# A change to a kernel

A Trainium2 kernel in Tile. Each change is traced through the code before it is run; then its result is given, and at the end why.

## The inputs

From the reference program:

~~~python
D_MODEL = 1024
BATCH = 1
SEQ = 256
DEPTH = 2
N_HEADS = 16
HEAD_DIM = D_MODEL // N_HEADS
N_KV_GROUPS = 4
HEADS_PER_GROUP = N_HEADS // N_KV_GROUPS
N_BRANCH = 3
CMP_LEN = 32
CMP_STRIDE = 16
CMP_HIDDEN = 4 * HEAD_DIM
SLC_LEN = 64
SLC_TOP_N = 16
WINDOW = 512
Q_BLOCK = 64
D_FF = 2816
CONV_WIDTH = 3
RMS_EPS = 1e-6
NEG_INF = -1e30
FORCE_SCORE = 1e30
kernel_name = "yoco_shortconv_nsa_macaron_trunk"
_drawn_inputs = setup_inputs
def setup_inputs(seed: int = 0) -> dict:
    key = jax.random.key(seed)
    ks = jax.random.split(key, 20)
    f32 = jnp.float32
    D = D_MODEL
    n_a = DEPTH // 2
    n_b = DEPTH - n_a
    kv_cols = N_BRANCH * 2 * N_KV_GROUPS * HEAD_DIM
    def dense(k, shape, fan_in):
        return jax.random.normal(k, shape, f32) * fan_in ** -0.5
    def small(k, shape, s):
        return jax.random.normal(k, shape, f32) * s
    return {
        "x": jax.random.normal(ks[0], (BATCH, SEQ, D), f32),
        "c": jax.random.normal(ks[1], (BATCH, D), f32),
        "ada_w": dense(ks[2], (DEPTH, D, 9 * D), D),
        "ada_b": small(ks[3], (DEPTH, 9 * D), 0.01),
        "norm_g": 1.0 + small(ks[4], (DEPTH, 3, 2, D), 0.05),
        "ffn_w_in": dense(ks[5], (DEPTH, 2, D, 2 * D_FF), D),
        "ffn_w_out": dense(ks[6], (DEPTH, 2, D_FF, D), D_FF),
        "a_w_in": dense(ks[7], (n_a, D, 3 * D), D),
        "a_conv": dense(ks[8], (n_a, CONV_WIDTH, D), CONV_WIDTH),
        "a_w_out": dense(ks[9], (n_a, D, D), D),
        "kv_norm_g": 1.0 + small(ks[10], (D,), 0.05),
        "kv_ada_w": dense(ks[11], (D, 2 * D), D),
        "kv_ada_b": small(ks[12], (2 * D,), 0.01),
        "kv_w": dense(ks[13], (D, kv_cols), D),
        "cmp_pos": small(ks[14], (2, CMP_LEN, HEAD_DIM), 0.1),
        "cmp_w1": dense(ks[15], (2, CMP_LEN * HEAD_DIM, CMP_HIDDEN), CMP_LEN * HEAD_DIM),
        "cmp_w2": dense(ks[16], (2, CMP_HIDDEN, HEAD_DIM), CMP_HIDDEN),
        "b_w_in": dense(ks[17], (n_b, D, N_HEADS * HEAD_DIM + N_BRANCH * N_HEADS), D),
        "b_w_out": dense(ks[18], (n_b, N_HEADS * HEAD_DIM, D), N_HEADS * HEAD_DIM),
    }
def setup_inputs(seed=0):
    import zlib
    import numpy as np
    out = dict(_drawn_inputs(seed))
    spreads = {}
    factors = {'ada_b': 2.838, 'kv_norm_g': 3.079, 'kv_ada_b': 8.0, 'cmp_pos': 9.158}
    for name, (base, spread) in spreads.items():
        noise = np.random.default_rng([zlib.crc32(name.encode()), seed]).standard_normal(out[name].shape)
        drawn = base * np.exp(spread * noise) if base else spread * noise
        out[name] = jnp.asarray(drawn.astype(out[name].dtype))
    for name, factor in factors.items():
        out[name] = (out[name] * factor).astype(out[name].dtype)
    return out
~~~

## The kernel

This version passes the check below. Parts that the changes do not touch are left out, as marked.

~~~python
from contextlib import ExitStack
import numpy as np
import concourse.bass as bass
import concourse.tile as tile
from concourse import mybir
from concourse._compat import with_exitstack
F32 = mybir.dt.float32
F32R = mybir.dt.float32r
AF = mybir.ActivationFunctionType
OP = mybir.AluOpType
AX = mybir.AxisListType
D = 1024
S = 256
KC = 8
FC = 22
NH = 16
EPS = 1e-6
ADA = [(1, 0, 2), (4, 3, 5), (7, 6, 8), (19, 18, None), (10, 9, 11), (13, 12, 14), (16, 15, 17)]
# ... lines 19 to 25 stand in the diff
    G_HEAD = 0.8
    def __init__(self, ctx, tc, aps):
        self.tc, self.nc, self.a = tc, tc.nc, aps
        self.const = ctx.enter_context(tc.tile_pool(name="const", bufs=1))
        self.wp = ctx.enter_context(tc.tile_pool(name="wp", bufs=1))
# ... lines 31 to 43 stand in the diff
        return self.pool
# ... lines 45 to 98 stand in the diff
        self.n_dma = self.n_spl = 0
    def w_dma(self, upto):
        while self.n_dma < min(upto, len(self.plan)):
            src, keys, _, n = self.plan[self.n_dma]
            t = self.wp.tile([128, 2048], F32, name="raw", bufs=self.RAW)
            w = n * max(len(keys), 1)
            self.nc.sync.dma_start(t[:, :w], src)
            self.raw[self.n_dma] = t
            self.n_dma += 1
    def fwd(self, n, g=0.0):
# ... lines 109 to 121 left out
        for i, last, hi, lo, raw in todo:
# ... lines 123 to 152 left out
    def g_dma(self, upto):
        while self.n_gd < min(upto, len(self.g_order)):
            t = self.gp.tile([128, D], F32, name="graw", bufs=self.GEM)
            self.nc.sync.dma_start(t, self.a["ada"][self.n_gd])
            self.g_raw[self.n_gd] = t
            self.n_gd += 1
# ... lines 159 to 191 left out
    def pump(self, rate):
        self.credit += rate
        while self.credit >= 1:
            self.g_step()
            self.credit -= 1
    def bank(self, name="in"):
        return self.ps.tile([128, 512], F32, name=name, bufs=2)
    def mm3(self, out, xh, xl, wh, wl, start, stop):
        mm = self.nc.tensor.matmul
# ... lines 201 to 210 stand in the diff
                self.mm3(o, self.hx[:, k, 0, ts], self.hx[:, k, 1, ts], wh[:, sl], wl[:, sl], k == 0, k == KC - 1)
# ... lines 212 to 228 stand in the diff
        o = self.bank("tr")
        for i in range(n):
            self.nc.tensor.transpose(o[:, i * 128:i * 128 + 128], src[:, i * 128:i * 128 + 128], self.ident)
        return o[:, :n * 128].rearrange("p (n t) -> p n t", n=n)
    def hilo(self, h, src):
        self.nc.scalar.activation(h[0], src, AF.Copy)
        self.nc.vector.tensor_sub(h[1], src, h[0].bitcast(F32))
    def row_of(self, m):
        self.g_need(m)
        for c in range(2):
            o = self.bank("tr")
            for i in range(4):
                self.nc.tensor.transpose(o[:, i * 128:i * 128 + 128],
                                         self.mod[:, m, 4 * c + i:4 * c + i + 1].to_broadcast([128, 128]), self.ident)
            self.nc.scalar.activation(self.G[:, c * 512:c * 512 + 512], o, AF.Copy)
    def squares(self, src, name, c):
        nc = self.nc
# ... lines 246 to 252 stand in the diff
            add(s[:, 2:3], s[:, 0:1], self.eps)
            return None
# ... lines 255 to 320 stand in the diff
        return self.pool.tile([128, 2, 2, S], F32R, name="H", bufs=4)
    def evac_in(self, o):
        nc = self.nc
        sg = self.tmp.tile([128, 256], F32, name="sg")
        ht = self.tmp.tile([128, 256], F32, name="ht", bufs=4)
        nc.scalar.activation(sg, o[:, 0:256], AF.Silu)
        nc.vector.tensor_mul(ht, o[:, 256:512], sg)
        return ht
    def turn_in(self, ht, H, t):
        ts = slice(t * 128, t * 128 + 128)
        o = self.turned(ht, 2)
# ... lines 332 to 392 stand in the diff
            if p < 2:
                cs = self.tmp.tile([128, 256], F32, name="sg")
# ... lines 395 to 404 stand in the diff
                    if t:
                        for i in range(2):
                            k = 4 * q + 2 * p + i
                            y = y1[:, k, :]
                            nc.vector.tensor_scalar(y, v[:, i, 2:], self.cw[:, 2, k:k + 1], None, op0=OP.mult)
                            nc.vector.scalar_tensor_tensor(y, v[:, i, 1:1 + S], self.cw[:, 1, k:k + 1], y,
# ... lines 411 to 456 stand in the diff
        for u in range(2):
            wh, wl = self.unit(*name, u)
            for k in range(4 * u, 4 * u + 4):
                for c in range(2):
                    sl = slice((k % 4 * 2 + c) * 128, (k % 4 * 2 + c) * 128 + 128)
                    hh, hl = self.hx[:, k, 0, :], self.hx[:, k, 1, :]
# ... lines 463 to 533 stand in the diff
            for j in range(8):
                jj = i * 8 + j
# ... lines 536 to 544 stand in the diff
        for e in range(2):
            o = self.bank("tr")[:, :120].rearrange("p (i n) -> p i n", i=2)
            for i in range(2):
                nc.tensor.transpose(o[:, i, :], self.hid[e][:60, i * 128:i * 128 + 128], self.ident[:60, :60])
            t = self.pool.tile([128, 2, 60], F32, name="hT", bufs=2)
            nc.vector.tensor_copy(t, o)
            self.hT.append(t)
    def cmp_keys(self):
        nc = self.nc
        kp = self.bank("tr")[:, :60]
# ... lines 555 to 570 left out
    def cmp_values(self):
        nc = self.nc
        vp = self.bank("tr")[:, :128].rearrange("p (a d) -> p a d", a=2)
        for a in range(2):
            for i in range(2):
                nc.tensor.matmul(vp[:, a, :], self.rep[a][:, i].rearrange("p c n -> p (c n)"), self.w2[:, i, 128:192],
                                 start=a == 0 and i == 0, stop=a == 1 and i == 1, skip_group_check=True)
        for a in range(2):
            nc.vector.tensor_mul(self.BD[:, 4 * a:4 * a + 4].rearrange("p c (h d) -> p (c h) d", h=2),
                                 vp[:, a, None, :].to_broadcast([128, 8, 64]),
                                 self.rmask[:, :, None].to_broadcast([128, 8, 64]))
    def att_pool(self):
        nc = self.nc
# ... lines 584 to 601 stand in the diff
        wh, wl = self.unit("q1", i - 2, u)
        for k in range(4 * u, 4 * u + 4):
            for c in range(2):
                sl = slice((k % 4 * 2 + c) * 128, (k % 4 * 2 + c) * 128 + 128)
                self.mm3(self.qo[:, c, :], wh[:, sl], wl[:, sl], self.hx[:, k, 0, :], self.hx[:, k, 1, :],
# ... lines 607 to 622 left out
        nc.scalar.activation(gv, o, AF.Exp, scale=-1.0)
# ... lines 624 to 653 left out
        self.cp = sf
# ... lines 655 to 658 left out
    def heads(self):
# ... lines 660 to 662 left out
        zb = self.Z.rearrange("p k t -> p (k t)")
        st = {}
# ... lines 665 to 673 stand in the diff
            for br in range(2):
                mm(s0[:, br, :], self.Q[p, c, 0:128], self.KT[p, br, c // 4, 0:128], start=br == 0, stop=br == 1,
                   skip_group_check=True)
            st[i] = (s0, s1)
        p3 = ap.tile([128, 512], F32, name="p3")
        self.small = ap.tile([128, 3, S], F32, name="small")
        def p_of(i):
            if i % 4 < 2:
                p = zb[:, i % 4 * 768:i % 4 * 768 + 768]
                p0, p1 = p[:, 512:], p[:, :512]
            else:
                p0 = self.small[:, i % 2, :]
# ... lines 686 to 749 left out
        done = fin = None
        for i in range(NH):
# ... lines 752 to 771 left out
            if i and i % 2 == 0:
                done = pv(i // 2 - 1)
# ... lines 774 to 777 left out
            if i < 4 or 8 <= i < 10:
                self.fwd(1)
            if i > 3:
                self.pump(self.G_HEAD)
# ... lines 782 to 829 stand in the diff
        self.Z = c.tile([128, 2, D], F32, name="z")
        self.hx = c.tile([128, KC, 2, S], F32R, name="hx")
        self.G = c.tile([128, D], F32, name="g")
        self.sc = self.gp.tile([128, D], F32, name="sc")
        self.mod = c.tile([128, 20, 8], F32, name="mod")
# ... lines 835 to 837 left out
        self.ident = sm[:, 320:448]
        self.r, self.r2 = [None, None], [None, None]
# ... lines 840 to 845 left out
        def first_dma():
            k = len(wf)
            if k % 2 == 0:
                wf.append(self.wp.tile([128, 2048], F32, name="raw", bufs=self.RAW))
            else:
                wf.append(wf[-1])
# ... lines 852 to 858 stand in the diff
        self.kvg = sm[:, 256:264]
        self.cw = sm[:, 264:288].rearrange("p (t k) -> p t k", t=3)
# ... lines 861 to 864 left out
        one = c.tile([128, KC], F32, name="one")
        nc.vector.tensor_scalar(one, self.modb[:, 1, :], 1.0, None, op0=OP.add)
        for t in range(2):
            for h in range(2):
                self.r2[t] = self.squares(self.X[:, t, h * 512:h * 512 + 512], "x%d" % t, h)
# ... lines 870 to 880 stand in the diff
            self.g_step()
            v = self.mod[:, 1, k:k + 1]
            nc.vector.scalar_tensor_tensor(v, v, one[:, k:k + 1], self.ng[:, 0, 0, 0, k:k + 1], op0=OP.add, op1=OP.mult)
            v = self.mod[:, 0, k:k + 1]
            nc.vector.tensor_add(v, v, self.modb[:, 0, k:k + 1])
            if k < 5:
# ... lines 887 to 908 stand in the diff
                self.turn_in(ht[b, t], self.Hs[b], t)()
        return first
    def run(self):
        self.w_init()
# ... lines 913 to 943 stand in the diff
    ca = np.ascontiguousarray
    r["x"] = ca(f["x"][0].reshape(2, 128, D).transpose(1, 0, 2))
    r["c"] = ca(f["c"])
    ada = np.concatenate([f["ada_w"].transpose(0, 2, 1).reshape(18, D, D), f["kv_ada_w"].T.reshape(2, D, D)])
    ada = ada.reshape(20, KC, 128, D)
# ... lines 949 to 958 left out
    def cols512(w, parts):
        v = w.reshape(2, 4, 128, -1).transpose(0, 2, 1, 3)
        return ca(np.stack([np.concatenate([v[..., o:o + n] for o, n in p], -1) for p in parts])).reshape(len(parts), 2, 128, 2048)
    def cols256(w, pairs):
        v = w.reshape(KC, 128, -1).transpose(1, 0, 2)
        return ca(np.stack([np.concatenate([v[:, :, o:o + 128] for o in p], -1) for p in pairs])).reshape(len(pairs), 128, 2048)
# ... lines 965 to 973 left out
    cu = [((D + p * 256, 256), (2 * D + p * 256, 256)) for p in range(4)]
    bb = [((q * 512, 512),) for q in range(2)]
    r["cv"] = cols512(aw, [cu[0], cu[1], bb[0], cu[2], cu[3], bb[1]])
# ... lines 977 to 983 stand in the diff
    heads = [(2 * (c // 4) + h) * 4 + c % 4 for c in range(8) for h in range(2)]
    order = np.concatenate([np.arange(64) + 64 * h for h in heads])
    bw = f["b_w_in"][0]
    r["q0"] = cols512(bw[:, order], [((0, 512),)])[0]
# ... lines 988 to 993 left out
def consts(heads):
    big = 1e32
# ... lines 996 to 1023 left out
~~~

## The check

Each version is built for the chip and then run in the instruction-level simulator with its race detector on. The run must end, and the outputs must be finite and agree with the reference within bounds. A version can fail by a data race, a semaphore race, a deadlock, NaN or inf, wrong values, a read of memory that it has not written, or a refusal by the build. The simulator fills memory that was never written with NaN and refuses most reads of bytes that still belong to an earlier tile. Tile gives a tile its slot at its first write; tiles of one tag take their slots in the order in which the code first writes them, while other ready work may be reordered; a deadlock over slots is found when the kernel is built.

## Change 1, to the kernel above

~~~diff
--- before.py
+++ after.py
@@ -19,7 +19,7 @@
 class Trunk:
     RAW = 3
     UNITS = 6
-    GEM = 4
+    GEM = 3
     G_FFN = (1.2, 1.1, 1.0, 0.35)
     G_CONV = 0.75
     G_KV = 0.5
@@ -31,13 +31,10 @@
         self.tmp = ctx.enter_context(tc.tile_pool(name="tmp", bufs=2))
         self.ps = ctx.enter_context(tc.tile_pool(name="ps", bufs=1, space=bass.MemoryType.PSUM))
         self.gp = ctx.enter_context(tc.tile_pool(name="gp", bufs=1))
-        self.low = ctx.enter_context(ExitStack())
         self.big = ctx.enter_context(ExitStack())
-        self.lower("cp")
         ctx.enter_context(tc.manual_schedule())
-    def lower(self, name):
-        self.low.close()
-        self.pers = self.low.enter_context(self.tc.tile_pool(name=name, bufs=1))
+    def quarter(self):
+        return self.wp.tile([128, 1024], F32, name="quarter", bufs=5)
     def swap(self, name):
         self.big.close()
         self.pool = self.big.enter_context(self.tc.tile_pool(name=name, bufs=1))
@@ -45,54 +42,59 @@
     def w_init(self):
         a = self.a
         p = self.plan = []
-        def wi(n, b, pools="AA"):
-            for h in range(2):
-                p.append((a["wi"][n, b, h], [("wi", n, b, 2 * h + i) for i in range(2)], pools[h], 1024))
         def half(name, src, h, pool="A"):
             p.append((src, [(*name, 2 * h + i) for i in range(2)], pool, 1024))
+        def wi(n, b, h, pool="A"):
+            half(("wi", n, b), a["wi"][n, b, h], h, pool)
         def wo(n, b):
             p.append((a["wo"][n, b], [("wo", n, b, i) for i in range(2)], "B", 1024))
-        def ffn(n, b0):
-            for b in range(b0, 10):
-                half(("wi", n, b + 1), a["wi"][n, b + 1, 0], 0)
-                if b0:
-                    for q in ((0, 1) if b == b0 else (b - 1,)):
-                        wo(n, q)
-                elif b:
-                    wo(n, b - 1)
-                half(("wi", n, b + 1), a["wi"][n, b + 1, 1], 1)
+        def ffn(n, late, pools="AAAB"):
+            if not late:
+                for i in range(4):
+                    wi(n, i // 2, i % 2, pools[i])
+                if n == 1:
+                    wi(n, 2, 0)
+                    wo(n, 0)
+                else:
+                    wo(n, 0)
+                    wi(n, 2, 0)
+                wi(n, 2, 1)
+            for b in range(2, 10):
+                wi(n, b + 1, 0)
+                if late and b == 2:
+                    wo(n, 0)
+                wo(n, b - 1)
+                wi(n, b + 1, 1)
             wo(n, 9)
             wo(n, 10)
-        def cv(j, h):
-            half(("cv", j), a["cv"][j, h], h)
-        wi(0, 2)
-        ffn(0, 2)
-        cv(0, 0), cv(0, 1)
-        for j in range(1, 6):
+        def cv(j, h, pool="A"):
+            half(("cv", j), a["cv"][j, h], h, pool)
+        wi(0, 2, 0), wi(0, 2, 1)
+        ffn(0, True)
+        for j in range(6):
             cv(j, 0)
             if j in (3, 4):
                 half(("ao",), a["ao"][j - 3], j - 3, "B")
-            cv(j, 1)
+            cv(j, 1, "AB"[j == 1])
         half(("ao",), a["ao"][2], 2)
         half(("ao",), a["ao"][3], 3)
-        wi(1, 0, "AB")
-        ffn(1, 0)
+        ffn(1, False, "ABAB")
         for h in range(2):
             half(("vv",), a["vv"][h], h)
-        for i in range(4):
-            half(("kw", i), a["kw"][i], 0)
-        p.extend((a["w1"][i], [], None, 2048) for i in range(4))
-        wi(2, 0)
-        ffn(2, 0)
+        for h in range(2):
+            half(("kk",), a["kk"][h], h, "AB"[h])
+        for i in range(2):
+            half(("kw", i), a["kw"][i], 0, "B")
+        ffn(2, False)
         for h in range(2):
             half(("q0",), a["q0"][h], h)
         p.append((a["bg"], [("bg", 0)], "A", 384))
+        p.extend((a["w1"][i], [], None, 2048) for i in range(4))
         for i in range(2):
             half(("q1", i), a["q1"][i], 0)
         for i in range(4):
             half(("bo",), a["bo"][i], i, "AAAB"[i])
-        wi(3, 0, "BA")
-        ffn(3, 0)
+        ffn(3, False, "BAAB")
         self.units = [(i, u) for i, q in enumerate(p) for u in range(len(q[1]))]
         self.whole = [i for i, q in enumerate(p) if not q[1]]
         self.raw, self.spl = {}, {}
@@ -201,10 +203,10 @@
         mm(out, xh, wh, start=start, stop=False, skip_group_check=True)
         mm(out, xh, wl, start=False, stop=False, skip_group_check=True)
         mm(out, xl, wh, start=False, stop=stop, skip_group_check=True)
-    def prod(self, name, t):
-        o = self.bank()
+    def prod(self, name, t, o=None, us=range(4)):
+        o = o or self.bank()
         ts = slice(t * 128, t * 128 + 128)
-        for u in range(4):
+        for u in us:
             wh, wl = self.unit(*name, u)
             for k in (2 * u, 2 * u + 1):
                 sl = slice(k % 2 * 512, k % 2 * 512 + 512)
@@ -212,17 +214,19 @@
             if t:
                 self.spl.pop((*name, u))
         return o
-    def prod_out(self, t, rows, first, last, free=True):
+    def prod_out(self, t, rows, first, last, each=None):
         ts = slice(t * 128, t * 128 + 128)
         if first:
-            self.y[t] = self.ps.tile([128, D], F32, name="y", bufs=2)
+            self.y[t] = [self.ps.tile([128, 512], F32, name="y", bufs=4) for _ in range(2)]
         un = [self.unit(*key) for _, key in rows]
         for c in range(2):
             sl = slice(c * 512, c * 512 + 512)
             for i, (h, _) in enumerate(rows):
-                self.mm3(self.y[t][:, sl], h[:, 0, ts], h[:, 1, ts], un[i][0][:, sl], un[i][1][:, sl],
+                self.mm3(self.y[t][c], h[:, 0, ts], h[:, 1, ts], un[i][0][:, sl], un[i][1][:, sl],
                          first and i == 0, last and i == len(rows) - 1)
-        if t and free:
+            if each:
+                each(c)
+        if t:
             for _, key in rows:
                 self.spl.pop(key)
     def turned(self, src, n):
@@ -246,7 +250,7 @@
         if c == 0:
             self.st = {**getattr(self, "st", {}), name: self.tmp.tile([128, 4], F32, name="st" + name)}
         s = self.st[name]
-        nc.scalar.activation(self.tmp.tile([128, 512], F32, name="junk"), src, AF.Square, scale=1.0 / 32,
+        nc.scalar.activation(self.tmp.tile([128, 512], F32, name="junk", bufs=1), src, AF.Square, scale=1.0 / 32,
                              accum_out=s[:, c:c + 1])
         add = lambda o, x, y, op=OP.add: nc.gpsimd.tensor_tensor(o, x, y, op=op)
         if c == 0:
@@ -255,66 +259,75 @@
         add(s[:, 3:4], s[:, 2:3], s[:, 1:2])
         add(s[:, 2:3], s[:, 3:4], self.mhalf, OP.pow)
         return s[:, 2:3]
-    def post_y(self, t, c):
+    def mean_y(self, t, c):
+        self.r[t] = self.squares(self.y[t][c], "y%d" % t, c)
+    def gated(self, t, c):
         sl = slice(c * 512, c * 512 + 512)
-        y = self.y[t][:, sl]
-        self.r[t] = self.squares(y, "y%d" % t, c)
-        self.nc.vector.tensor_mul(self.Z[:, t, sl], y, self.G[:, sl])
-    def post_x(self, t, c, sq=True):
+        self.nc.vector.tensor_mul(self.Z[:, t, sl], self.y[t][c], self.G[:, sl])
+    def post_x(self, t, c):
         sl = slice(c * 512, c * 512 + 512)
         x = self.X[:, t, sl]
         self.nc.vector.scalar_tensor_tensor(x, self.Z[:, t, sl], self.r[t], x, op0=OP.mult, op1=OP.add)
-        if sq:
-            self.r2[t] = self.squares(x, "x%d" % t, c)
+    def mean_x(self, t, c):
+        self.r2[t] = self.squares(self.X[:, t, c * 512:c * 512 + 512], "x%d" % t, c)
     def normed(self, t, c):
         sl = slice(c * 512, c * 512 + 512)
         self.nc.vector.tensor_scalar(self.Z[:, t, sl], self.X[:, t, sl], self.r2[t], None, op0=OP.mult)
-    def h_of(self, k, p, ts, ma, mb, n=128):
-        nc = self.nc
-        a, b = self.mod[:, ma, k:k + 1], self.mod[:, mb, k:k + 1]
-        h = self.tmp.tile([128, n], F32, name="h32", bufs=4)
-        hi = self.hx[:, k, 0, ts]
-        if k % 2 or n > 128:
-            nc.scalar.activation(h, p, AF.Identity, bias=b, scale=a)
-            nc.scalar.activation(hi, h, AF.Copy)
-        else:
-            nc.scalar.activation(hi, p, AF.Identity, bias=b, scale=a)
-            nc.vector.tensor_scalar(h, p, a, b, op0=OP.mult, op1=OP.add)
-        nc.vector.tensor_sub(self.hx[:, k, 1, ts], h, hi.bitcast(F32))
-        return h
-    def h_half(self, t, c, ma, mb, between=()):
+    def h_turned(self, t):
+        return [self.turned(self.Z[:, t, c * 512:c * 512 + 512], 4) for c in range(2)]
+    def h_split(self, t, p, ma, mb, between={}):
+        nc = self.nc
         ts = slice(t * 128, t * 128 + 128)
-        o = self.turned(self.Z[:, t, c * 512:c * 512 + 512], 4)
-        def rest():
-            for i in range(4):
-                self.h_of(4 * c + i, o[:, i, :], ts, ma, mb)
-                if i < len(between):
-                    between[i]()
-        return rest
-    def turn_over(self, second, ma, mb, first_in, mid=None):
+        a, b = self.mod[:, ma, :], self.mod[:, mb, :]
+        hi, lo = self.hx[:, :, 0, ts], self.hx[:, :, 1, ts]
+        h = [self.tmp.tile([128, 4, 128], F32, name="h32") for _ in range(2)]
+        for k in range(4):
+            nc.scalar.activation(h[0][:, k, :], p[0][:, k, :], AF.Identity, bias=b[:, k:k + 1], scale=a[:, k:k + 1])
+            nc.scalar.activation(hi[:, k, :], h[0][:, k, :], AF.Copy)
+            if k == 0:
+                nc.vector.tensor_mul(h[1], p[1], a[:, 4:8, None].to_broadcast([128, 4, 128]))
+            nc.vector.tensor_sub(lo[:, k, :], h[0][:, k, :], hi[:, k, :].bitcast(F32))
+            if k == 0:
+                nc.vector.tensor_add(h[1], h[1], b[:, 4:8, None].to_broadcast([128, 4, 128]))
+            if k in between:
+                between[k]()
+        nc.scalar.activation(hi[:, 4:8, :], h[1], AF.Copy)
+        nc.vector.tensor_sub(lo[:, 4:8, :], h[1], hi[:, 4:8, :].bitcast(F32))
+    def turn_over(self, rows, ma, mb, first, mid=None, more=(1, 2)):
         self.g_need(ma)
         self.g_need(mb)
+        def each0(c):
+            if c == 0 and mid:
+                mid()
+            self.mean_y(0, c)
+            self.gated(0, c)
+        def each1(c):
+            if c == 0:
+                for i in range(2):
+                    self.post_x(0, i)
+                    self.mean_x(0, i)
+                self.gated(1, 0)
+                self.mean_y(1, 0)
+        self.prod_out(0, rows, False, True, each0)
+        self.prod_out(1, rows, False, True, each1)
+        self.normed(0, 0)
+        self.normed(0, 1)
+        self.mean_y(1, 1)
+        self.gated(1, 1)
         P = lambda f, *a: lambda: f(*a)
-        self.post_y(0, 0)
-        self.post_y(0, 1)
-        second()
-        self.post_x(0, 0)
-        self.post_x(0, 1)
-        self.post_y(1, 0)
-        self.normed(0, 0)
-        e0 = self.h_half(0, 0, ma, mb, [P(self.post_y, 1, 1), P(self.post_x, 1, 0), P(self.post_x, 1, 1)])
-        self.normed(0, 1)
-        e1 = self.h_half(0, 1, ma, mb, [P(self.normed, 1, 0), P(self.normed, 1, 1)])
-        e0()
-        e1()
-        b0 = first_in(0)
-        e0 = self.h_half(1, 0, ma, mb)
-        e1 = self.h_half(1, 1, ma, mb)
-        if mid:
-            mid(b0)
-        e0()
-        e1()
-        return b0
+        self.h_split(0, self.h_turned(0), ma, mb, {1: P(self.post_x, 1, 0), 2: P(self.post_x, 1, 1)})
+        for i in range(2):
+            self.mean_x(1, i)
+        first[0]()
+        self.fwd(more[0])
+        self.normed(1, 0)
+        self.normed(1, 1)
+        self.fwd(more[1])
+        first[1]()
+        p = self.h_turned(1)
+        first[2]()
+        self.h_split(1, p, ma, mb)
+        first[3]()
     def ffn_pool(self):
         self.swap("fp")
     def H_tile(self):
@@ -332,61 +345,82 @@
         return lambda: self.hilo((H[:, :, 0, ts], H[:, :, 1, ts]), o)
     def rows(self, n, b):
         return [(self.Hs[b][:, i], ("wo", n, b, i)) for i in range(2)]
-    def ffn(self, n, b0, first, mg, nxt):
+    def pair(self, name, evac):
+        o = {}
+        def p0():
+            o[0] = self.prod((*name, 0), 0)
+        def p1():
+            evac(0, 0, o.pop(0))
+            o[1] = self.prod((*name, 1), 0, None, range(2))
+        def p2():
+            self.prod((*name, 1), 0, o[1], range(2, 4))
+        def p3():
+            evac(1, 0, o.pop(1))
+        return p0, p1, p2, p3
+    def ffn_first(self, n):
+        self.ht = {}
+        return self.pair(("wi", n), lambda b, t, o: self.ht.__setitem__((b, t), self.evac_in(o)))
+    def ffn_head(self, n):
         g = self.G_FFN[n]
+        ht = self.ht
+        H = self.Hs = {b: self.H_tile() for b in range(2)}
+        o = self.prod(("wi", n, 0), 1)
+        for b in range(2):
+            self.turn_in(ht[b, 0], H[b], 0)()
+        self.fwd(2, g)
+        ht[0, 1] = self.evac_in(o)
+        o = self.prod(("wi", n, 1), 1)
+        self.turn_in(ht[0, 1], H[0], 1)()
+        self.fwd(2, g)
+        ht[1, 1] = self.evac_in(o)
         self.y = [None, None]
+        self.prod_out(0, self.rows(n, 0), True, False)
+        self.turn_in(ht[1, 1], H[1], 1)()
+        self.fwd(2, g)
+        self.prod_out(1, self.rows(n, 0), True, False)
+    def ffn(self, n, mg, nxt, first=None):
+        g = self.G_FFN[n]
         Hs = self.Hs
-        late = None
-        wait = list(range(b0))
-        done = 0
-        for b in range(b0, 11):
+        wait = [1]
+        if first is not None:
+            wait = [0, 1]
+            self.y = [None, None]
+        new = first is not None
+        for b in range(2, 11):
             last = b == 10
-            o = first if b == b0 and first is not None else self.prod(("wi", n, b), 0)
-            if late:
-                late()
-                late = None
-            h0 = self.evac_in(o) if last or b == b0 else None
+            o = self.prod(("wi", n, b), 0) if first is None else first
+            first = None
             self.fwd(3 if last else 2, g)
-            h0 = h0 or self.evac_in(o)
+            h0 = self.evac_in(o)
             o = self.prod(("wi", n, b), 1)
-            if not wait:
-                self.fwd(2, g)
-            else:
-                self.fwd(3 if last else 2 * len(wait), g)
+            self.fwd(3 if last else 2 * len(wait), g)
             h1 = self.evac_in(o)
             H = Hs[b] = self.H_tile()
+            self.turn_in(h0, H, 0)()
+            if last:
+                self.fwd(3)
+                return nxt(self.rows(n, 9) + self.rows(n, 10), lambda: self.turn_in(h1, H, 1)())
+            for i, q in enumerate(wait):
+                self.prod_out(0, self.rows(n, q), new and i == 0, False)
+            e = self.turn_in(h1, H, 1)
+            self.fwd(1, g / 2)
+            e()
+            self.fwd(1, g / 2)
+            for i, q in enumerate(wait):
+                self.prod_out(1, self.rows(n, q), new and i == 0, False)
+                Hs.pop(q)
+            new = False
+            wait = [b]
             if b == 7:
                 self.row_of(mg)
-            self.turn_in(h0, H, 0)()
-            if last:
-                rows = self.rows(n, 9) + self.rows(n, 10)
-                self.prod_out(0, rows, False, True)
-                def second():
-                    self.turn_in(h1, H, 1)()
-                    self.fwd(2)
-                    self.prod_out(1, rows, False, True)
-                return nxt(second)
-            if wait:
-                for i, q in enumerate(wait):
-                    self.prod_out(0, self.rows(n, q), done == 0 and i == 0, False)
-                e = self.turn_in(h1, H, 1)
-                self.fwd(1, g / 2)
-                e()
-                self.fwd(1, g / 2)
-                for i, q in enumerate(wait):
-                    self.prod_out(1, self.rows(n, q), done == 0 and i == 0, False)
-                done += len(wait)
-            else:
-                late = lambda h1=h1, H=H: self.turn_in(h1, H, 1)()
-            wait = [b]
-    def conv(self, first, nxt):
-        nc = self.nc
-        self.y = [None, None]
+    def conv_first(self):
+        nc = self.nc
         y1 = self.Z.rearrange("p t c -> p (t c)").rearrange("p (k t) -> p k t", k=KC)
         V = {}
-        Hs = {}
+        Hs = self.Hs = {}
         zero = self.tmp.tile([128, 2], F32, name="zero", bufs=1)
         nc.vector.memset(zero, 0.0)
+        then = self.then = {}
         def evac(j, t, o):
             ts = slice(t * 128, t * 128 + 128)
             q, p = divmod(j, 3)
@@ -395,10 +429,10 @@
                 vt = self.tmp.tile([128, 256], F32, name="ht", bufs=4)
                 nc.scalar.activation(cs, o[:, 0:256], AF.Copy)
                 nc.vector.tensor_mul(vt, o[:, 256:512], cs)
-                def then():
+                def f():
                     tr = self.turned(vt, 2)
                     if t == 0:
-                        V[j] = self.pers.tile([128, 2, 2 + S], F32, name="V", bufs=2)
+                        V[j] = self.quarter()[:, :2 * (2 + S)].rearrange("p (i t) -> p i t", i=2)
                         nc.vector.tensor_copy(V[j][:, :, 0:2], zero[:, None, :].to_broadcast([128, 2, 2]))
                     v = V[j]
                     nc.scalar.activation(v[:, :, 2 + t * 128:130 + t * 128], tr, AF.Copy)
@@ -411,46 +445,52 @@
                                                            op0=OP.mult, op1=OP.add)
                             nc.vector.scalar_tensor_tensor(y, v[:, i, :S], self.cw[:, 0, k:k + 1], y,
                                                            op0=OP.mult, op1=OP.add)
-                return then
-            bs = self.pers.tile([128, 512], F32, name="bs", bufs=2)
-            nc.scalar.activation(bs, o, AF.Copy)
-            def then():
-                tr = self.turned(bs, 4)
-                m = self.pers.tile([128, 4, 128], F32, name="m", bufs=2)
-                nc.vector.tensor_mul(m, tr, y1[:, 4 * q:4 * q + 4, ts])
-                for i in range(2):
-                    if t == 0:
-                        Hs[2 * q + i] = self.H_tile()
-                    H = Hs[2 * q + i]
-                    self.hilo((H[:, :, 0, ts], H[:, :, 1, ts]), m[:, 2 * i:2 * i + 2, :])
-            return then
+            else:
+                bm = self.quarter()
+                bs, m = bm[:, :512], bm[:, 512:].rearrange("p (i t) -> p i t", i=4)
+                nc.scalar.activation(bs, o, AF.Copy)
+                def f():
+                    tr = self.turned(bs, 4)
+                    nc.vector.tensor_mul(m, tr, y1[:, 4 * q:4 * q + 4, ts])
+                    for i in range(2):
+                        if t == 0:
+                            Hs[2 * q + i] = self.H_tile()
+                        H = Hs[2 * q + i]
+                        self.hilo((H[:, :, 0, ts], H[:, :, 1, ts]), m[:, 2 * i:2 * i + 2, :])
+            then[j, t] = f
+        self.evac = evac
+        return self.pair(("cv",), evac)
+    def conv(self, nxt):
         g = self.G_CONV
-        then = None
-        o = first
-        for j in range(6):
-            if j:
-                o = self.prod(("cv", j), 0)
-            if then:
-                then()
-            if j == 0:
-                then = evac(j, 0, o)
-            self.fwd(3 if j in (2, 3) else 2, g)
-            if j:
-                then = evac(j, 0, o)
+        Hs, evac, then = self.Hs, self.evac, self.then
+        self.y = [None, None]
+        o = self.prod(("cv", 0), 1)
+        then[0, 0]()
+        then[1, 0]()
+        self.fwd(2, g)
+        evac(0, 1, o)
+        o = self.prod(("cv", 1), 1)
+        then[0, 1]()
+        self.fwd(2, g)
+        evac(1, 1, o)
+        for j in range(2, 6):
+            o = self.prod(("cv", j), 0)
+            then[j - 1, 1]()
+            self.fwd(2, g)
+            evac(j, 0, o)
             o = self.prod(("cv", j), 1)
-            then()
-            self.fwd(3 if j in (2, 3) else 2, g)
-            then = evac(j, 1, o)
+            then[j, 0]()
+            self.fwd(4 if j in (2, 3) else 2, g)
+            evac(j, 1, o)
             if j == 4:
                 self.row_of(5)
         rows = lambda a, b: [(Hs[k // 2][:, k % 2], ("ao", k)) for k in range(a, b)]
         self.prod_out(0, rows(0, 4), True, False)
-        then()
+        then[5, 1]()
         self.fwd(2, g)
         self.prod_out(1, rows(0, 4), True, False)
-        self.fwd(2, g)
-        self.prod_out(0, rows(4, 8), False, True)
-        return nxt(lambda: self.prod_out(1, rows(4, 8), False, True))
+        self.fwd(2)
+        return nxt(rows(4, 8), None)
     def proj(self, name):
         o = self.bank().rearrange("p (c t) -> p c t", c=2)
         mm = self.nc.tensor.matmul
@@ -463,71 +503,82 @@
                     self.mm3(o[:, c, :], wh[:, sl], wl[:, sl], hh, hl, k == 0 and c == 0, k == KC - 1)
             self.spl.pop((*name, u))
         return o
+    def kv_evac(self, b, t, o):
+        nc = self.nc
+        if b == 0:
+            nc.scalar.activation(self.VN[:, t], o.rearrange("p (b k) -> p b k", b=2), AF.Copy)
+            return
+        ks = self.tmp.tile([128, 4, 128], F32, name="h32")
+        nc.scalar.activation(ks.rearrange("p n t -> p (n t)"), o, AF.Copy)
+        def f():
+            tr = self.turned(ks.rearrange("p n t -> p (n t)"), 4)
+            nc.scalar.activation(self.KT[:, :, :, t * 128:t * 128 + 128], tr.rearrange("p (b a) t -> p b a t", b=2),
+                                 AF.Copy)
+        self.then[t] = f
+    def kv_first(self):
+        v = lambda t, **k: t.rearrange("p (a b c) -> p a b c", **k)
+        self.KT = v(self.quarter(), a=2, b=2)
+        self.VN = v(self.quarter(), a=2, b=2)
+        self.BD = self.quarter().rearrange("p (a b) -> p a b", a=8)
+        self.KC = self.const.tile([128, 2, 32], F32, name="KC")
+        self.then = {}
+        o = {}
+        def p0():
+            o[0] = self.prod(("vv",), 0)
+        def p1():
+            self.kv_evac(0, 0, o[0])
+            o[1] = self.prod(("kk",), 0, None, range(2))
+        def p2():
+            self.prod(("kk",), 0, o[1], range(2, 4))
+        def p3():
+            self.kv_evac(1, 0, o[1])
+        return p0, p1, p2, p3
     def kv_side(self, first):
-        nc, a = self.nc, self.a
-        kp = self.pool
-        pp = self.pers
-        self.KT = pp.tile([128, 2, 2, S], F32, name="KT")
-        self.VN = pp.tile([128, 2, 2, S], F32, name="VN")
-        self.BD = pp.tile([128, 8, 128], F32, name="BD")
-        self.KC = pp.tile([128, 2, 32], F32, name="KC")
-        self.w2 = kp.tile([128, 2, 192], F32, name="w2")
-        nc.sync.dma_start(self.w2, a["w2"])
-        self.rmask = kp.tile([128, 8], F32, name="rmask")
-        nc.sync.dma_start(self.rmask, a["cst"][:, 768:776])
-        T2 = self.T2 = kp.tile([128, 2, 4, S], F32, name="T2")
+        nc = self.nc
         g = self.G_KV
-        def vn(t, o):
-            nc.scalar.activation(self.VN[:, t], o.rearrange("p (b k) -> p b k", b=2), AF.Copy)
-        vn(0, first)
-        self.fwd(2, g)
-        o = self.prod(("vv",), 1)
-        vn(1, o)
-        self.fwd(2, g)
+        T2 = []
         for e in range(2):
             b = self.proj(("kw", e))
+            if e == 0:
+                self.then[0]()
+            T2.append(self.H_tile().rearrange("p a b t -> p (a b) t").bitcast(F32))
             kc = self.BD[:, 4 * e:4 * e + 4].rearrange("p (a b) n -> p a (b n)", a=2)
             nc.scalar.activation(kc, b, AF.Copy)
-            v = T2[:, e].rearrange("p (a h) t -> p a h t", h=2)
+            v = T2[e].rearrange("p (a h) t -> p a h t", h=2)
             nc.gpsimd.dma_start(v[0:64, :, 0, :], kc[0:64])
             nc.gpsimd.dma_start(v[0:64, :, 1, :], kc[64:128])
             nc.gpsimd.dma_start(v[64:128, :, 0, 0:S - 1], kc[0:64, :, 1:])
             nc.gpsimd.dma_start(v[64:128, :, 1, 0:S - 1], kc[64:128, :, 1:])
-            self.fwd(2, g)
-        for br in range(2):
-            b = self.proj(("kw", 2 + br))
-            nc.scalar.activation(self.KT[:, br], b, AF.Copy)
-            if br:
-                self.pump(g)
-            bT = self.blocks_of(br)
-            if br == 0:
-                bT0 = bT
+            self.fwd(0 if e else 2, g)
         self.g_need(10)
         self.g_need(9)
-        e = [self.h_half(0, c, 10, 9) for c in range(2)]
-        self.compress(0, bT0)
-        e[0]()
-        e[1]()
-        e = [self.h_half(1, c, 10, 9) for c in range(2)]
-        self.compress(1, bT)
-        e[0]()
-        e[1]()
+        o = self.prod(("vv",), 1)
+        p = self.h_turned(0)
+        self.h_split(0, p, 10, 9)
+        self.kv_evac(0, 1, o)
         self.fwd(2, g)
-        self.cmp_hidden()
-        self.cmp_keys()
-        self.cmp_values()
+        o = self.prod(("kk",), 1)
         self.fwd(2, g)
-    def blocks_of(self, e):
-        bT = self.pool.tile([128, 16, 4, 15], F32, name="bT", bufs=2)
+        self.kv_evac(1, 1, o)
+        self.bT = [self.blocks_of(e, T2[e]) for e in range(2)]
+        first[0]()
+        self.then[1]()
+        self.fwd(2, g)
+        p = self.h_turned(1)
+        first[1]()
+        self.h_split(1, p, 10, 9)
+        first[2]()
+        first[3]()
+    def blocks_of(self, e, T2):
+        bT = self.quarter()[:, :960].rearrange("p (j g n) -> p j g n", j=16, g=4)
         for g in range(4):
-            src = self.T2[:, e, g, :]
+            src = T2[:, g, :]
             ov = bass.AP(tensor=src.tensor, offset=src.offset, ap=[list(src.ap[0]), [2, 16], [16, 15]])
             self.nc.vector.tensor_add(bT[:, :, g, :], ov, self.pos[:, e, :, None].to_broadcast([128, 16, 15]))
         return bT
-    def compress(self, e, bT):
-        nc = self.nc
-        if e == 0:
-            self.hid = []
+    def compress(self, e):
+        nc = self.nc
+        bT = self.bT[e]
         o = self.bank()[:, :S]
         for i in range(2):
             w, free = self.w_whole()
@@ -536,9 +587,11 @@
                 nc.tensor.matmul(o[:60], bT[:, jj].rearrange("p g n -> p (g n)"), w[:, j * 256:j * 256 + 256],
                                  start=jj == 0, stop=jj == 15)
             free()
-        hd = self.pool.tile([128, S], F32, name="hd", bufs=2)
-        nc.scalar.activation(hd[:60], o[:60], AF.Gelu_apprx_tanh)
-        self.hid.append(hd)
+        def then():
+            hd = self.pool.tile([128, S], F32, name="hd", bufs=2)
+            nc.scalar.activation(hd[:60], o[:60], AF.Gelu_apprx_tanh)
+            self.hid[e] = hd
+        return then
     def cmp_hidden(self):
         nc = self.nc
         self.hT = []
@@ -584,18 +637,37 @@
         ap = self.swap("ap")
         self.cst = cs = ap.tile([128, self.a["cst"].shape[1]], F32, name="cst")
         nc.sync.dma_start(cs, self.a["cst"])
+        self.w2 = ap.tile([128, 2, 192], F32, name="w2")
+        nc.sync.dma_start(self.w2, self.a["w2"])
         self.dist = cs[:, 0:256]
         self.biasc = cs[:, 256:768]
+        self.rmask = cs[:, 768:776]
         self.someok = cs[:, 776:778]
         self.Q = ap.tile([128, KC, S], F32, name="q")
         self.G3 = ap.tile([128, 2, 3, 16], F32, name="G3")
-    def q_first(self, t, o):
-        qs = self.pool.tile([128, 512], F32, name="qs", bufs=2)
+        self.hid = {}
+    def q_evac(self, t, o):
+        qs = self.tmp.tile([128, 4, 128], F32, name="h32").rearrange("p n t -> p (n t)")
         self.nc.scalar.activation(qs, o, AF.Copy, scale=-0.125)
         def then():
             tr = self.turned(qs, 4)
             self.nc.scalar.activation(self.Q[:, 0:4, t * 128:t * 128 + 128], tr, AF.Copy)
         return then
+    def q_first(self):
+        o = {}
+        def p0():
+            o[0] = self.prod(("q0",), 0)
+        def p1():
+            o[1] = self.q_evac(0, o[0])
+            o[2] = self.compress(0)
+        def p2():
+            o[3] = self.compress(1)
+        def p3():
+            self.att_pool()
+            o[2]()
+            o[3]()
+            self.then = o[1]
+        return p0, p1, p2, p3
     def q_half(self, i, u):
         if u == 0:
             self.qo = self.bank().rearrange("p (c t) -> p c t", c=2)
@@ -665,9 +737,8 @@
         def scores(i):
             c, h = divmod(i, 2)
             p = slice(64 * h, 64 * h + 64)
-            s = self.ps.tile([128, D], F32, name="y", bufs=2)
-            s1 = s[:, 0:512].rearrange("p (b k) -> p b k", b=2)
-            s0 = s[:, 512:768].rearrange("p (b k) -> p b k", b=2)
+            s1, s0 = (self.ps.tile([128, 512], F32, name="y", bufs=4)[:, :n].rearrange("p (b k) -> p b k", b=2)
+                      for n in (512, 256))
             for br in range(2):
                 mm(s1[:, br, :], self.Q[p, c, 128:256], self.KT[p, br, c // 4, :], start=br == 0, stop=br == 1,
                    skip_group_check=True)
@@ -782,48 +853,54 @@
         done = pv(NH // 2 - 1)
         evac_hi(*done)
         evac_lo(*done)
-    def nsa(self, first, nxt):
-        then = self.q_first(0, first)
-        self.fwd(1)
+    def nsa(self, nxt):
         o = self.prod(("q0",), 1)
-        then()
-        then = self.q_first(1, o)
+        self.then()
+        self.cmp_hidden()
+        then = self.q_evac(1, o)
         self.gates()
         then()
-        self.fwd(1)
+        self.cmp_keys()
+        self.fwd(2)
+        self.cmp_values()
         self.heads()
         self.y = [None, None]
         self.ffn_pool()
         self.row_of(14)
         rows = lambda a, b: [(self.hx[:, k], ("bo", k)) for k in range(a, b)]
         self.prod_out(0, rows(0, 4), True, False)
+        self.fwd(4)
+        self.prod_out(1, rows(0, 4), True, False)
         self.fwd(2)
-        self.prod_out(1, rows(0, 4), True, False)
-        self.fwd(4)
-        self.prod_out(0, rows(4, 8), False, True)
-        return nxt(lambda: self.prod_out(1, rows(4, 8), False, True))
-    def end(self, second):
-        nc = self.nc
-        def out(t):
+        return nxt(rows(4, 8), None)
+    def end(self, rows, mid):
+        nc = self.nc
+        def out(t, c):
+            tr = self.turned(self.X[:, t, c * 512:c * 512 + 512], 4)
+            o = self.tmp.tile([128, 4, 128], F32, name="h32")
+            if c:
+                nc.vector.tensor_copy(o, tr)
+            else:
+                nc.scalar.activation(o, tr, AF.Copy)
+            nc.sync.dma_start(self.a["out"][:, 4 * c:4 * c + 4, t * 128:t * 128 + 128], o)
+        def each0(c):
+            if c == 0:
+                mid()
+            self.mean_y(0, c)
+            self.gated(0, c)
+        def each1(c):
+            if c == 0:
+                self.post_x(0, 0)
+                self.post_x(0, 1)
+            self.mean_y(1, c)
+            self.gated(1, c)
+        self.prod_out(0, rows, False, True, each0)
+        self.prod_out(1, rows, False, True, each1)
+        for t in range(2):
             for c in range(2):
-                tr = self.turned(self.X[:, t, c * 512:c * 512 + 512], 4)
-                o = self.tmp.tile([128, 4, 128], F32, name="junk")
-                if c:
-                    nc.vector.tensor_copy(o, tr)
-                else:
-                    nc.scalar.activation(o, tr, AF.Copy)
-                nc.sync.dma_start(self.a["out"][:, 4 * c:4 * c + 4, t * 128:t * 128 + 128], o)
-        for c in range(2):
-            self.post_y(0, c)
-        second()
-        for c in range(2):
-            self.post_x(0, c, False)
-        for c in range(2):
-            self.post_y(1, c)
-        out(0)
-        for c in range(2):
-            self.post_x(1, c, False)
-        out(1)
+                if t:
+                    self.post_x(1, c)
+                out(t, c)
     def start(self):
         nc, a, c = self.nc, self.a, self.const
         self.X = c.tile([128, 2, D], F32, name="x")
@@ -852,7 +929,7 @@
             nc.sync.dma_start(wf[k][:, k % 2 * 1024:k % 2 * 1024 + 1024], a["wf"][k])
         self.g_dma(2)
         first_dma()
-        self.g_dma(4)
+        self.g_dma(3)
         first_dma()
         self.modb = sm[:, 0:160].rearrange("p (m k) -> p m k", m=20)
         self.ng = sm[:, 160:256].rearrange("p (l s e k) -> p l s e k", l=2, s=3, e=2)
@@ -870,11 +947,11 @@
         for t in range(2):
             for h in range(2):
                 self.normed(t, h)
-        xT = [self.ps.tile([128, D], F32, name="y", bufs=2) for _ in range(2)]
+        xT = [self.ps.tile([128, 512], F32, name="y", bufs=4) for _ in range(4)]
         for t in range(2):
             for k in range(KC):
-                at = k % 4 * 256 + t * 128
-                nc.tensor.transpose(xT[k // 4][:, at:at + 128], self.Z[:, t, k * 128:k * 128 + 128], self.ident)
+                at = k % 2 * 256 + t * 128
+                nc.tensor.transpose(xT[k // 2][:, at:at + 128], self.Z[:, t, k * 128:k * 128 + 128], self.ident)
         wave = [[self.bank("tr" if b else "in") for _ in range(2)] for b in range(2)]
         for k in range(KC):
             self.g_step()
@@ -887,22 +964,28 @@
                 self.g_dma(self.n_g + self.GEM)
             if k + 2 < KC:
                 first_dma()
-            h = self.h_of(k, xT[k // 4][:, k % 4 * 256:k % 4 * 256 + 256], slice(0, S), 1, 0, S)
+            h = self.tmp.tile([128, 4, 128], F32, name="h32").rearrange("p n t -> p (n t)")[:, :S]
+            nc.scalar.activation(h, xT[k // 2][:, k % 2 * 256:k % 2 * 256 + 256], AF.Identity,
+                                 bias=self.mod[:, 0, k:k + 1], scale=self.mod[:, 1, k:k + 1])
+            nc.scalar.activation(self.hx[:, k, 0, :], h, AF.Copy)
+            nc.vector.tensor_sub(self.hx[:, k, 1, :], h, self.hx[:, k, 0, :].bitcast(F32))
             for b in range(2):
                 for t in range(2):
                     at = k % 2 * 1024 + b * 512
                     nc.tensor.matmul(wave[b][t], h[:, t * 128:t * 128 + 128], wf[k][:, at:at + 512],
                                      start=k == 0, stop=k == KC - 1, skip_group_check=True)
-            if k % 2 and k > 2:
+            if k % 2 and 2 < k < 6:
                 self.w_dma(k // 2)
+            if k == 6:
+                self.w_dma(3)
+                self.fwd(2)
         self.g_done |= {0, 1}
-        self.w_dma(3)
         self.Hs = {b: self.H_tile() for b in range(2)}
-        self.fwd(4)
         ht = {}
         for t in range(2):
             for b in range(2):
                 ht[b, t] = self.evac_in(wave[b][t])
+        self.fwd(2)
         first = self.prod(("wi", 0, 2), 0)
         for b in range(2):
             for t in range(2):
@@ -913,31 +996,23 @@
         self.g_init()
         self.ffn_pool()
         first = self.start()
-        def over(name, ma, mb, n=None):
-            return lambda second: self.turn_over(second, ma, mb, lambda t: self.prod(name, t))
-        first = self.ffn(0, 2, first, 2, over(("cv", 0), 4, 3))
-        first = self.conv(first, over(("wi", 1, 0), 7, 6))
-        def to_kv(second):
-            return self.turn_over(second, 19, 18, lambda t: self.prod(("vv",), t))
-        self.Hs = {}
-        first = self.ffn(1, 0, first, 8, to_kv)
-        self.big.close()
-        self.lower("kv")
-        self.swap("kp")
-        self.kv_side(first)
-        self.ffn_pool()
-        self.Hs = {}
-        first = self.ffn(2, 0, None, 11, over(("q0",), 13, 12))
-        self.att_pool()
-        first = self.nsa(first, over(("wi", 3, 0), 16, 15))
-        self.Hs = {}
-        self.ffn(3, 0, first, 17, self.end)
+        def over(first, ma, mb, **more):
+            return lambda rows, mid: self.turn_over(rows, ma, mb, first(), mid, **more)
+        self.ffn(0, 2, over(self.conv_first, 4, 3), first)
+        self.conv(over(lambda: self.ffn_first(1), 7, 6, more=(2, 2)))
+        self.ffn_head(1)
+        self.ffn(1, 8, over(self.kv_first, 19, 18))
+        self.kv_side(self.ffn_first(2))
+        self.ffn_head(2)
+        self.ffn(2, 11, over(self.q_first, 13, 12, more=(0, 0)))
+        self.nsa(over(lambda: self.ffn_first(3), 16, 15, more=(2, 2)))
+        self.ffn_head(3)
+        self.ffn(3, 17, self.end)
 @with_exitstack
 def trunk_kernel(ctx, tc, aps):
     t = Trunk(ctx, tc, aps)
     t.run()
     t.big.close()
-    t.low.close()
 def lay(inp):
     f = {n: np.asarray(v) for n, v in inp.items()}
     r = {}
@@ -977,7 +1052,8 @@
     r["ao"] = rows2(f["a_w_out"][0])
     kv = f["kv_w"]
     r["vv"] = cols512(kv, [((768, 256), (1280, 256))])[0]
-    r["kw"] = cols256(kv, [(o * 256, o * 256 + 128) for o in (0, 1, 2, 4)])
+    r["kk"] = cols512(kv, [((512, 256), (1024, 256))])[0]
+    r["kw"] = cols256(kv, [(o * 256, o * 256 + 128) for o in (0, 1)])
     r["w1"] = ca(f["cmp_w1"].reshape(2, 2, 8, 128, 256).transpose(0, 1, 3, 2, 4)).reshape(4, 128, 2048)
     w2 = f["cmp_w2"].reshape(2, 2, 128, 64)
     r["w2"] = ca(np.concatenate([w2[0], w2[0], w2[1]], -1).transpose(1, 0, 2))
~~~

### Trace

1. The diff in order.
 - Constants: `GEM` 4→3; the `low` pools are removed; a new `quarter` tag in `wp` (4 KiB per partition, bufs=5).
 - `w_init`: plan order and the A/B pools.
 - `prod`/`prod_out`: an optional bank `o`, unit range `us`, and hook `each`; `y` becomes four one-bank tiles.
 - `junk`: bufs=1. `post_y` is split into `mean_y` and `gated`.
 - `h_of`/`h_half` (tag `h32`, [128,128], bufs=4) become `h_turned`/`h_split` (tag `h32`, [128,4,128], no bufs).
 - `turn_over` is rewritten with four `first` callbacks.
 - `pair`, `ffn_first`, `ffn_head`, `ffn`: software pipelining of the first blocks.
 - Conv: V, bs and m move to quarters.
 - KV: KT, VN, BD and bT move to quarters, T2 to H tiles; keys come through `kk`, transposed from an `h32` tile.
 - `compress` moves into `q_first`; `qs` moves from its own tag to `h32`.
 - `scores` takes two one-bank `y` tiles; `end`, `start`, `run` and `lay` follow.

2. PSUM. Do the tags still fit? `in` has 2 banks, `tr` 2, and `y` goes from two 4 KiB tiles to four 2 KiB tiles, which is 4 banks. The total is 8, as PSUM has. `xT` takes four `y` tiles: k//2 runs 0..3 and `k % 2 * 256 + t * 128` ends at 512. `wave` takes all four `in`/`tr` banks. The count closes.

3. Quarters in conv. The first writes in order are V[0], V[1] (`then[0, 0]()`, `then[1, 0]()`), bm(2,0), bm(2,1), V[3], V[4], bm(5,0), bm(5,1). The sixth, V[4], needs V[0]'s slot, whose last read is in `then[0, 1]()`, before j=2. V holds 2·258=516 of 1024 floats. Nothing stalls here.

4. Quarters in kv. VN, KT, BD and two bT make exactly 5, and the conv ones are dead by then. KT is written for t=0 by `then[0]()` and for t=1 by `then[1]()`. The `kk` columns 512..767 and 1024..1279 give chunk n = 2·br + a, matching `"p (b a) t -> p b a t"`. VN gets both t. T2's upper half leaves column 255 unwritten; the read in `blocks_of` reaches 2·15+16·14=254. Closed by `0:S - 1`.

5. hx in `kv_side`. Is t=0 overwritten before its readers finish? The two `kw` projections read both halves and come before `self.h_split(0, p, 10, 9)`; `prod(("vv",), 1)` and `prod(("kk",), 1)` read columns 128..255, and those change only in `h_split(1, ...)`, after them. The order of accesses is sound.

6. H tiles. Conv holds Hs[0..3], four of bufs=4. T2 takes two after ffn 1's rows 9 and 10 have been used, and `blocks_of` reads T2 before `ffn_head(2)` needs two. No excess.

7. Tag `h32`: how many are alive together? The pool is `self.tmp`, opened with `bufs=2`, and the new calls `self.tmp.tile([128, 4, 128], F32, name="h32")` give no bufs, so there are 2 slots. Each `h_split` has two alive: h[0] and h[1] are both first written at k == 0, and h[1] is read until the last `tensor_sub`. So any third holder across an `h_split` is fatal.

8. The kv holder `ks`. `kv_first`'s p3 writes it after `h_split(1)`, and `then[0]()` reads it before the next `h_split(0)`. The t=1 one is written after `h_split(0)`, and `self.then[1]()` reads it before `h_split(1)`. Never three at once; this user of the tag is clean.

9. The q holder `qs`, through `turn_over` for ffn 2 with `q_first` and `more=(0, 0)`:
 - `self.h_split(0, ...)`: h[0], h[1] fill both slots, then are done.
 - `first[0]()`: `prod(("q0",), 0)`.
 - `first[1]()`: p1 runs `o[1] = self.q_evac(0, o[0])`. Its `activation(qs, o, AF.Copy, scale=-0.125)` is issued at once, so qs takes a slot. Only the inner `then`, which transposes qs, is deferred.
 - `p = self.h_turned(1)`, then `first[2]()` (`compress(1)`).
 - `self.h_split(1, p, ma, mb)`: h[0] takes the other slot. h[1], first written by `nc.vector.tensor_mul(h[1], p[1], ...)`, needs a third while qs is still alive.

10. Can qs be released before that? Its only reader is `turned(qs, 4)` inside `then`. p3 merely stores it: `self.then = o[1]`. The call `self.then()` stands in `nsa`, after `o = self.prod(("q0",), 1)`. That product reads hx columns 128..255, which `h_split(1)` writes; in particular `lo[:, 0, :]` comes from a VectorE `tensor_sub` issued right behind the blocked `tensor_mul`, and under `tc.manual_schedule()` VectorE issues its instructions in the order in which the code places them. So h[1] waits for qs, qs for the transposes, the transposes stand behind the product on TensorE, and the product waits for hx, which waits behind h[1]. The cycle is complete.

11. Could reordering rescue it by running the qs transposes early? The context is entered under `tc.manual_schedule()`, and the code places those transposes after the product on the same engine. The qs of the version before had `name="qs", bufs=2` in the att pool, so this hold is new. Could `q_evac`'s `.rearrange` make it another tag? It renames nothing: the tile is created with `name="h32"`.

12. Remaining places.
 - `att_pool()` runs in p3 before the deferred gelu writes `hd`, so `hd` lands in the new pool.
 - `end` uses `h32` one at a time, after every `h_split`.
 - `first()` is evaluated ahead of `turn_over`, but `rows` and `mid` hold their own H tiles, so resetting `self.Hs` is harmless.
 - `scores` writes one bank per tile.
 - The unit splitting (`fwd`, `unit`, `w_whole`) is left out, so the plan order cannot be fully checked.

13. Weighing. The `h32` cycle does not depend on timing: three live tiles in two slots, with the third's slot freed only by work that depends on it. A slot deadlock is found at build time, before any value is computed. No race, unwritten read or wrong layout turned up on the printed lines. The forecast is a deadlock over the `h32` slots at the turn from ffn 2 into the attention block.

Verdict before the run: it deadlocks (chance of passing: 7 in 100).

### Result

The version deadlocked.

~~~text
DeadlockException: Deadlock detected!
Tile h32_6191 (needed by I-6194, InstTensorTensor from kernel.py::288) is waiting for a slot of tag 'h32' (without tag= or offset=, a tile's tag is its name) of pool 'tmp' (bufs=2); all of that tag's slots are held by h32_6136, h32_6190.
Tile in_6222 (needed by I-6223, InstMatmult from kernel.py::203) is waiting for a slot of tag 'in' (without tag= or offset=, a tile's tag is its name) of pool 'ps' (bufs=2); all of that tag's slots are held by in_6138, in_6169.
Tile raw_6349 (needed by I-6350, InstDMACopy from kernel.py::107) is waiting for a slot of tag 'raw' (without tag= or offset=, a tile's tag is its name) of pool 'wp' (bufs=3); all of that tag's slots are held by raw_6157, raw_6178, raw_6188.
If the tiles on a line above must be live at the same time, raise bufs= for their tag or give some of them another tag.
  line 1095, in kernel: with tile.TileContext(nc) as tc:
~~~

## Trying a fix

Steps 9 and 10 found this fault. The refused tile h32_6191 is h[1] of `h_split(1)`, first written by `tensor_mul`. Holder h32_6136 is likely the first `qs`, h32_6190 is h[0]. The waiting in_6222 is likely the second `q0` product, stuck behind the same knot.

~~~diff
--- before.py
+++ after.py
@@ -648,5 +648,8 @@
         self.hid = {}
     def q_evac(self, t, o):
-        qs = self.tmp.tile([128, 4, 128], F32, name="h32").rearrange("p n t -> p (n t)")
+        if t == 0:
+            qs = self.Z[:, 0, 0:512]
+        else:
+            qs = self.tmp.tile([128, 4, 128], F32, name="h32").rearrange("p n t -> p (n t)")
         self.nc.scalar.activation(qs, o, AF.Copy, scale=-0.125)
         def then():
~~~

`Z[:, 0]` is last read by `h_turned(0)`, before `q_evac(0, ...)`, and `self.then()` transposes it before `gates` and `heads`. The second turn uses only `Z[:, 1]`, so `h_split(1)` gets both `h32` slots. The t = 1 `qs` is written after that split. No space is added. The risk lies in what the deadlock hid: left-out lines of `gates`, `heads` and the weight splitting, and the last FFN. Chance of passing: 80 in 100.

The patched version passed the check.

The patched version passed the check; it was not run on a chip. That confirms that with the first `qs` out of `h32` the build completes, and shows no second fault. It bears out that `h32_6136` is the first `qs`, the only tile that the patch takes out of `h32`. That `in_6222` is the second `q0` product stays a likely reading. The patch cures the fault for the check and keeps the change whole; it gives up only the free use of that half of `Z[:, 0]` until `self.then()` has read it. Giving `h32` a third buffer is another place to mend only if about 1.2 KiB per partition is first freed elsewhere, untried here.

## Why change 1 failed

A tile takes its slot at its first write, by the rules of the check, and Tile holds the slot until the tile's last access. A tile whose reader is deferred must therefore not share a full tag with work that this reader waits for. Before the change `qs` had a tag of its own, with two buffers, and `h_of` took its `h32` tiles one at a time from four.

On a chip. The build stops while the instructions are being ordered, so no program exists and nothing reaches a chip.

The trace in hindsight. Steps 9 and 10 decided the case, and the message and the passing run bear them out.

Step 1 has one false detail: it gives the old `h32` as "[128,128], bufs=4". The old code has `[128, n]` with n=128 by default, and `start` passes S, so 256 there. Step 7's "any third holder across an `h_split` is fatal" is too broad: a holder whose reader does not depend on that split would only make `h[1]` wait. Step 10 supplies the dependence that makes it fatal here.

Steps 2 and 9 did not note that both `in` banks stay held by `compress` until p3, which fits the message's second line. Step 12 rightly left the unit plan open because the unit splitting is left out; the patched version settles that it builds. Steps 3, 4 and 6, which found no stall over quarters and H tiles, are borne out too, since the patch leaves those lines alone.

To carry over. When a buffer with a deferred reader is moved onto a shared tag, count the tiles of that tag alive between its first write and the place where the deferred reader is actually called. Check too whether that reader stands behind work that needs another slot of the same tag.
